# Reordering at two layer-internal hand-overs: the second pair of branch-gate reads on ScalarE, and the first RWKV head-pair preparation on VectorE

A Trainium2 kernel in raw Bass, reviewed for correctness before it was run.

## The reference

~~~python
import jax, jax.numpy as jnp
from jax import lax
import numpy as np
D_MODEL = 1024
BATCH = 1
SEQ = 256
DEPTH = 2
DEC_BATCH = 8
DEC_SEQ = 8
PAST_LEN = 2048
PAGE_SIZE = 128
A_HEADS = 8
A_HEAD_DIM = 64
A_WIDTH = A_HEADS * A_HEAD_DIM
DECAY_LORA = 64
AAA_LORA = 64
GATE_LORA = 128
A_PROJ = 3 * A_WIDTH + DECAY_LORA + AAA_LORA + GATE_LORA
B_BLOCKS = 8
B_WIDTH = 512
B_BLOCK = B_WIDTH // B_BLOCKS
CONV_W = 4
LRU_C = 8.0
C_HEADS = 4
C_KDIM = 128
C_VDIM = 128
C_KWIDTH = C_HEADS * C_KDIM
C_WIDTH = C_HEADS * C_VDIM
CHUNK = 64
N_IN = A_PROJ + 2 * B_WIDTH + 2 * C_KWIDTH + 2 * C_WIDTH + 3 * D_MODEL
D_FF = 2816
RMS_EPS = 1e-6
GN_EPS = 64e-5
kernel_name = 'hybrid_rwkv7_rglru_hgrn2_decode_step'
def rmsnorm(x, g):
    xf = x.astype(jnp.float32)
    y = xf * lax.rsqrt(jnp.mean(xf * xf, axis=-1, keepdims=True) + RMS_EPS)
    return (y * g.astype(jnp.float32)).astype(x.dtype)
def swiglu(x, wg, wu, wd):
    return (jax.nn.silu(x @ wg) * (x @ wu)) @ wd
def rwkv7_mixer(p, shift_prev, s0, mu, w0, w2, a0, a2, g2, k_k, k_a, r_k, ln_g, ln_b):
    f32 = jnp.float32
    bsz, t_len, _ = p.shape
    prev = jnp.concatenate([shift_prev[:, None, :].astype(p.dtype), p[:, :-1]], axis=1)
    xs = p + mu * (prev - p)
    r, k, v, w1, a1, g1 = jnp.split(xs, [A_WIDTH, 2 * A_WIDTH, 3 * A_WIDTH, 3 * A_WIDTH + DECAY_LORA, 3 * A_WIDTH + DECAY_LORA + AAA_LORA], axis=-1)
    w = -jax.nn.softplus(-(w0 + jnp.tanh(w1) @ w2).astype(f32)) - 0.5
    decay = jnp.exp(-jnp.exp(w))
    a = jax.nn.sigmoid((a0 + a1 @ a2).astype(f32))
    g = (jax.nn.sigmoid(g1) @ g2).astype(f32)
    hs = (bsz, t_len, A_HEADS, A_HEAD_DIM)
    hp = (A_HEADS, A_HEAD_DIM)
    r = r.astype(f32).reshape(hs)
    k = k.astype(f32).reshape(hs)
    v = v.astype(f32).reshape(hs)
    decay = decay.reshape(hs)
    a = a.reshape(hs)
    kk = k * k_k.astype(f32).reshape(hp)
    kk = kk / jnp.maximum(jnp.sqrt(jnp.sum(kk * kk, axis=-1, keepdims=True)), 1e-12)
    k = k * (1.0 + (a - 1.0) * k_a.astype(f32).reshape(hp))
    def step(s, inp):
        r_t, w_t, k_t, v_t, kk_t, b_t = inp
        s_kk = jnp.einsum('bhvk,bhk->bhv', s, -kk_t)
        s = s * w_t[:, :, None, :] + s_kk[..., None] * b_t[:, :, None, :] + v_t[..., None] * k_t[:, :, None, :]
        return s, jnp.einsum('bhvk,bhk->bhv', s, r_t)
    xs_t = tuple(jnp.moveaxis(z, 1, 0) for z in (r, decay, k, v, kk, kk * a))
    s_last, y = lax.scan(step, s0.astype(f32), xs_t)
    y = jnp.moveaxis(y, 0, 1)
    mean = jnp.mean(y, axis=-1, keepdims=True)
    var = jnp.mean(jnp.square(y - mean), axis=-1, keepdims=True)
    y = (y - mean) * lax.rsqrt(var + GN_EPS) * ln_g.astype(f32).reshape(hp) + ln_b.astype(f32).reshape(hp)
    y = y + jnp.sum(r * k * r_k.astype(f32), axis=-1, keepdims=True) * v
    out = (y.reshape(bsz, t_len, A_WIDTH) * g).astype(p.dtype)
    return out, p[:, -1], s_last
def _lin_combine(earlier, later):
    a1, b1 = earlier
    a2, b2 = later
    return a1 * a2, a2 * b1 + b2
def rglru_mixer(p, conv_prev, h0, conv_w, conv_b, wa, ba, wx, bx, lam):
    f32 = jnp.float32
    bsz, t_len, _ = p.shape
    xb, gb = jnp.split(p, [B_WIDTH], axis=-1)
    xpad = jnp.concatenate([conv_prev.astype(p.dtype), xb], axis=1)
    xc = conv_b
    for j in range(CONV_W):
        xc = xc + xpad[:, j:j + t_len] * conv_w[j]
    xh = xc.reshape(bsz, t_len, B_BLOCKS, B_BLOCK)
    r = jax.nn.sigmoid((jnp.einsum('btgi,gij->btgj', xh, wa).reshape(bsz, t_len, B_WIDTH) + ba).astype(f32))
    i = jax.nn.sigmoid((jnp.einsum('btgi,gij->btgj', xh, wx).reshape(bsz, t_len, B_WIDTH) + bx).astype(f32))
    log_a = -LRU_C * r * jax.nn.softplus(-lam.astype(f32))
    a = jnp.exp(log_a)
    b = jnp.sqrt(-jnp.expm1(2.0 * log_a)) * i * xc.astype(f32)
    a_cum, b_cum = lax.associative_scan(_lin_combine, (a, b), axis=1)
    h = a_cum * h0.astype(f32)[:, None, :] + b_cum
    out = (h * jax.nn.gelu(gb.astype(f32))).astype(p.dtype)
    return out, xpad[:, t_len:], h[:, -1]
def hgrn2_mixer(p, s0, lb, norm_g):
    f32 = jnp.float32
    bsz, t_len, _ = p.shape
    q, fz, iv, gz = jnp.split(p, [C_KWIDTH, 2 * C_KWIDTH, 2 * C_KWIDTH + C_WIDTH], axis=-1)
    q = jax.nn.silu(q.astype(f32)).reshape(bsz, t_len, C_HEADS, C_KDIM)
    f = lb + (1.0 - lb) * jax.nn.sigmoid(fz.astype(f32))
    logf = jnp.log(f).reshape(bsz, t_len, C_HEADS, C_KDIM)
    k = (1.0 - f).reshape(bsz, t_len, C_HEADS, C_KDIM)
    v = iv.astype(f32).reshape(bsz, t_len, C_HEADS, C_VDIM)
    c = min(CHUNK, t_len)
    n_chunks = -(-t_len // c)
    pad = n_chunks * c - t_len
    def to_chunks(z):
        z = jnp.pad(z, ((0, 0), (0, pad), (0, 0), (0, 0)))
        return z.reshape(bsz, n_chunks, c, C_HEADS, -1).transpose(1, 0, 3, 2, 4)
    mask = jnp.tril(jnp.ones((c, c), dtype=bool))
    def step(s, inp):
        q_c, lf_c, k_c, v_c = inp
        g_cum = jnp.cumsum(lf_c, axis=2)
        o_inter = jnp.einsum('bhtk,bhkv->bhtv', q_c * jnp.exp(g_cum), s)
        diff = g_cum[:, :, :, None, :] - g_cum[:, :, None, :, :]
        dec = jnp.exp(jnp.where(mask[:, :, None], diff, -jnp.inf))
        att = jnp.einsum('bhtk,bhsk,bhtsk->bhts', q_c, k_c, dec)
        o = o_inter + jnp.einsum('bhts,bhsv->bhtv', att, v_c)
        g_last = g_cum[:, :, -1:, :]
        s = jnp.exp(g_last)[:, :, 0, :, None] * s + jnp.einsum('bhsk,bhsv->bhkv', k_c * jnp.exp(g_last - g_cum), v_c)
        return s, o
    s_last, o = lax.scan(step, s0.astype(f32), tuple(to_chunks(z) for z in (q, logf, k, v)))
    o = o.transpose(1, 0, 3, 2, 4).reshape(bsz, n_chunks * c, C_HEADS, C_VDIM)[:, :t_len]
    o = o * lax.rsqrt(jnp.mean(o * o, axis=-1, keepdims=True) + RMS_EPS) * norm_g.astype(f32).reshape(C_HEADS, C_VDIM)
    out = (o.reshape(bsz, t_len, C_WIDTH) * jax.nn.silu(gz.astype(f32))).astype(p.dtype)
    return out, s_last
def token_mix(u, l, P, lb_l, s_rwkv, s_shift, s_lru, s_conv, s_hgrn):
    proj = u @ P['w_in'][l]
    pa, pb, pc, pg = jnp.split(proj, [A_PROJ, A_PROJ + 2 * B_WIDTH, A_PROJ + 2 * B_WIDTH + 2 * C_KWIDTH + 2 * C_WIDTH], axis=-1)
    oa, n_shift, n_rwkv = rwkv7_mixer(pa, s_shift, s_rwkv, P['rwkv_mu'][l], P['rwkv_w0'][l], P['rwkv_w2'][l], P['rwkv_a0'][l], P['rwkv_a2'][l], P['rwkv_g2'][l], P['rwkv_k_k'][l], P['rwkv_k_a'][l], P['rwkv_r_k'][l], P['rwkv_ln_g'][l], P['rwkv_ln_b'][l])
    ob, n_conv, n_lru = rglru_mixer(pb, s_conv, s_lru, P['lru_conv_w'][l], P['lru_conv_b'][l], P['lru_wa'][l], P['lru_ba'][l], P['lru_wx'][l], P['lru_bx'][l], P['lru_lam'][l])
    oc, n_hgrn = hgrn2_mixer(pc, s_hgrn, lb_l, P['hgrn_norm_g'][l])
    ga, gb, gc = jnp.split(jax.nn.sigmoid(pg), 3, axis=-1)
    merged = ga * (oa @ P['proj_a'][l]) + gb * (ob @ P['proj_b'][l]) + gc * (oc @ P['proj_c'][l])
    return merged @ P['w_out'][l], (n_rwkv, n_shift, n_lru, n_conv, n_hgrn)
def run_trunk(x, s_rwkv, s_shift, s_lru, s_conv, s_hgrn, P, lb):
    collected = ([], [], [], [], [])
    for l in range(DEPTH):
        h = swiglu(rmsnorm(x, P['ffn1_pre_g'][l]), P['ffn1_wg'][l], P['ffn1_wu'][l], P['ffn1_wd'][l])
        x = x + 0.5 * rmsnorm(h, P['ffn1_post_g'][l])
        m, new = token_mix(rmsnorm(x, P['mix_pre_g'][l]), l, P, lb[l], s_rwkv[l], s_shift[l], s_lru[l], s_conv[l], s_hgrn[l])
        x = x + rmsnorm(m, P['mix_post_g'][l])
        h = swiglu(rmsnorm(x, P['ffn2_pre_g'][l]), P['ffn2_wg'][l], P['ffn2_wu'][l], P['ffn2_wd'][l])
        x = x + 0.5 * rmsnorm(h, P['ffn2_post_g'][l])
        for lst, t in zip(collected, new):
            lst.append(t)
    dt = s_rwkv.dtype
    return x, tuple(jnp.stack(lst, axis=0).astype(dt) for lst in collected)
def setup_inputs(seed: int = 0) -> dict:
    key = jax.random.key(seed)
    ks = iter(jax.random.split(key, 80))
    f32 = jnp.float32
    def nrm(shape, scale):
        return scale * jax.random.normal(next(ks), shape, f32)
    def gain(shape):
        return 1.0 + nrm(shape, 0.05)
    def unif(shape, lo, hi):
        return jax.random.uniform(next(ks), shape, f32, lo, hi)
    D, L = D_MODEL, DEPTH
    inp = {}
    inp['x_prompt'] = nrm((BATCH, SEQ, D), 1.0)
    inp['x_sample'] = nrm((DEC_BATCH, DEC_SEQ, D), 1.0)
    inp['state_rwkv'] = nrm((L, DEC_BATCH, A_HEADS, A_HEAD_DIM, A_HEAD_DIM), 0.1)
    inp['state_shift'] = nrm((L, DEC_BATCH, A_PROJ), 1.0)
    inp['state_lru'] = nrm((L, DEC_BATCH, B_WIDTH), 0.5)
    inp['state_conv'] = nrm((L, DEC_BATCH, CONV_W - 1, B_WIDTH), 1.0)
    inp['state_hgrn'] = nrm((L, DEC_BATCH, C_HEADS, C_KDIM, C_VDIM), 0.5)
    inp['ffn1_pre_g'] = gain((L, D))
    inp['ffn1_post_g'] = gain((L, D))
    inp['ffn1_wg'] = nrm((L, D, D_FF), D ** -0.5)
    inp['ffn1_wu'] = nrm((L, D, D_FF), D ** -0.5)
    inp['ffn1_wd'] = nrm((L, D_FF, D), D_FF ** -0.5)
    inp['mix_pre_g'] = gain((L, D))
    inp['mix_post_g'] = gain((L, D))
    inp['w_in'] = nrm((L, D, N_IN), D ** -0.5)
    inp['rwkv_mu'] = unif((L, A_PROJ), 0.0, 1.0)
    inp['rwkv_w0'] = nrm((L, A_WIDTH), 0.5)
    inp['rwkv_w2'] = nrm((L, DECAY_LORA, A_WIDTH), 0.1)
    inp['rwkv_a0'] = nrm((L, A_WIDTH), 0.1)
    inp['rwkv_a2'] = nrm((L, AAA_LORA, A_WIDTH), 0.1)
    inp['rwkv_g2'] = nrm((L, GATE_LORA, A_WIDTH), GATE_LORA ** -0.5)
    inp['rwkv_k_k'] = 0.85 + nrm((L, A_WIDTH), 0.05)
    inp['rwkv_k_a'] = gain((L, A_WIDTH))
    inp['rwkv_r_k'] = nrm((L, A_HEADS, A_HEAD_DIM), 0.1)
    inp['rwkv_ln_g'] = gain((L, A_WIDTH))
    inp['rwkv_ln_b'] = nrm((L, A_WIDTH), 0.02)
    inp['lru_conv_w'] = nrm((L, CONV_W, B_WIDTH), 0.5)
    inp['lru_conv_b'] = nrm((L, B_WIDTH), 0.02)
    inp['lru_wa'] = nrm((L, B_BLOCKS, B_BLOCK, B_BLOCK), B_BLOCK ** -0.5)
    inp['lru_ba'] = nrm((L, B_WIDTH), 0.02)
    inp['lru_wx'] = nrm((L, B_BLOCKS, B_BLOCK, B_BLOCK), B_BLOCK ** -0.5)
    inp['lru_bx'] = nrm((L, B_WIDTH), 0.02)
    inp['lru_lam'] = unif((L, B_WIDTH), 2.0, 6.0)
    inp['hgrn_lb_logits'] = nrm((L, C_KWIDTH), 1.0)
    inp['hgrn_norm_g'] = gain((L, C_WIDTH))
    inp['proj_a'] = nrm((L, A_WIDTH, D), A_WIDTH ** -0.5)
    inp['proj_b'] = nrm((L, B_WIDTH, D), B_WIDTH ** -0.5)
    inp['proj_c'] = nrm((L, C_WIDTH, D), C_WIDTH ** -0.5)
    inp['w_out'] = nrm((L, D, D), D ** -0.5)
    inp['ffn2_pre_g'] = gain((L, D))
    inp['ffn2_post_g'] = gain((L, D))
    inp['ffn2_wg'] = nrm((L, D, D_FF), D ** -0.5)
    inp['ffn2_wu'] = nrm((L, D, D_FF), D ** -0.5)
    inp['ffn2_wd'] = nrm((L, D_FF, D), D_FF ** -0.5)
    return inp
def reference(x_prompt, x_sample, state_rwkv, state_shift, state_lru, state_conv, state_hgrn,
              ffn1_pre_g, ffn1_post_g, ffn1_wg, ffn1_wu, ffn1_wd,
              mix_pre_g, mix_post_g, w_in,
              rwkv_mu, rwkv_w0, rwkv_w2, rwkv_a0, rwkv_a2, rwkv_g2, rwkv_k_k, rwkv_k_a, rwkv_r_k, rwkv_ln_g, rwkv_ln_b,
              lru_conv_w, lru_conv_b, lru_wa, lru_ba, lru_wx, lru_bx, lru_lam,
              hgrn_lb_logits, hgrn_norm_g,
              proj_a, proj_b, proj_c, w_out,
              ffn2_pre_g, ffn2_post_g, ffn2_wg, ffn2_wu, ffn2_wd):
    P = {
        'ffn1_pre_g': ffn1_pre_g, 'ffn1_post_g': ffn1_post_g, 'ffn1_wg': ffn1_wg, 'ffn1_wu': ffn1_wu, 'ffn1_wd': ffn1_wd,
        'mix_pre_g': mix_pre_g, 'mix_post_g': mix_post_g, 'w_in': w_in,
        'rwkv_mu': rwkv_mu, 'rwkv_w0': rwkv_w0, 'rwkv_w2': rwkv_w2, 'rwkv_a0': rwkv_a0, 'rwkv_a2': rwkv_a2,
        'rwkv_g2': rwkv_g2, 'rwkv_k_k': rwkv_k_k, 'rwkv_k_a': rwkv_k_a, 'rwkv_r_k': rwkv_r_k,
        'rwkv_ln_g': rwkv_ln_g, 'rwkv_ln_b': rwkv_ln_b,
        'lru_conv_w': lru_conv_w, 'lru_conv_b': lru_conv_b, 'lru_wa': lru_wa, 'lru_ba': lru_ba,
        'lru_wx': lru_wx, 'lru_bx': lru_bx, 'lru_lam': lru_lam,
        'hgrn_norm_g': hgrn_norm_g,
        'proj_a': proj_a, 'proj_b': proj_b, 'proj_c': proj_c, 'w_out': w_out,
        'ffn2_pre_g': ffn2_pre_g, 'ffn2_post_g': ffn2_post_g, 'ffn2_wg': ffn2_wg, 'ffn2_wu': ffn2_wu, 'ffn2_wd': ffn2_wd,
    }
    lb_cum = jnp.cumsum(jax.nn.softmax(hgrn_lb_logits.astype(jnp.float32), axis=0), axis=0)
    lb = lb_cum - lb_cum[0]
    bp = x_prompt.shape[0]
    dt = state_rwkv.dtype
    y_prompt, p_st = run_trunk(
        x_prompt,
        jnp.zeros((DEPTH, bp, A_HEADS, A_HEAD_DIM, A_HEAD_DIM), dt),
        jnp.zeros((DEPTH, bp, A_PROJ), dt),
        jnp.zeros((DEPTH, bp, B_WIDTH), dt),
        jnp.zeros((DEPTH, bp, CONV_W - 1, B_WIDTH), dt),
        jnp.zeros((DEPTH, bp, C_HEADS, C_KDIM, C_VDIM), dt),
        P, lb)
    y_sample, s_st = run_trunk(x_sample, state_rwkv, state_shift, state_lru, state_conv, state_hgrn, P, lb)
    return (y_prompt, y_sample, p_st[0], p_st[1], p_st[2], p_st[3], p_st[4], s_st[0], s_st[1], s_st[2], s_st[3], s_st[4])
_drawn_inputs = setup_inputs
def setup_inputs(seed=0):
    import zlib
    import numpy as np
    out = dict(_drawn_inputs(seed))
    spreads = {}
    factors = {'rwkv_k_k': 4.31, 'lru_ba': 8.0, 'lru_bx': 7.509}
    for name, (base, spread) in spreads.items():
        noise = np.random.default_rng([zlib.crc32(name.encode()), seed]).standard_normal(out[name].shape)
        drawn = base * np.exp(spread * noise) if base else spread * noise
        out[name] = __import__('jax').numpy.asarray(drawn.astype(out[name].dtype))
    for name, factor in factors.items():
        out[name] = (out[name] * factor).astype(out[name].dtype)
    return out
~~~

## The kernel before

This version passed the check below.

Parts that the change does not touch are left out, as marked.

~~~python
from contextlib import ExitStack
import numpy as np
import concourse.bass as bass
from concourse import mybir
F32 = mybir.dt.float32
F32R = mybir.dt.float32r
U32 = mybir.dt.uint32
ALU = mybir.AluOpType
ACT = mybir.ActivationFunctionType
AX = mybir.AxisListType
P = 128
D = 1024
KD = D // P
L = 2
TP = 256
NB = 8
TS = 8
T = TP + NB * TS
DFF = 2816
KF = DFF // P
CH = 64
NCH = T // CH
HP = 4
BLK = 2048
EPS = 1e-6
GN_EPS = 64e-5
EM05 = float(np.exp(-0.5))
B_F1, B_A, B_B, B_C, B_G0, B_G1, B_PROJ, B_OUT, B_F2, NBLK = 0, 34, 42, 46, 54, 58, 66, 72, 76, 110
NFF = 2 * (B_A - B_F1)
Q_F1, Q_A, Q_B, Q_C, Q_G0, Q_G1, Q_PROJ, Q_OUT, Q_F2, NPAIR = 0, 26, 34, 38, 46, 50, 58, 70, 74, 100
PARAMS = [("ffn1_pre_g", 8), ("ffn1_post_g", 8), ("mix_pre_g", 8), ("mix_post_g", 8), ("ffn2_pre_g", 8),
# ... lines 32 to 34 left out
PCOL = {}
# ... lines 36 to 39 left out
NPARAM = _n
# ... lines 41 to 66 left out
CONST_AT = constants()[1]
NCONST = sum(w for _, w in CONST_AT.values())
def trunk(nc, xT, wstream, smallw, params, logits, consts, st_shift, st_rwkv, st_lru, st_conv, st_hgrn,
          yT, o_shift, o_rwkv, o_lru, o_conv, o_hgrn):
    ctx = ExitStack()
    with ctx:
        def sb(name, *shape):
            return ctx.enter_context(nc.sbuf_tensor(name, [P, *shape], F32))
        def shared(name, *shape, views=()):
            with ExitStack() as before:
                split = [before.enter_context(nc.sbuf_tensor(n, [P, *s], F32R)) for n, s in views]
            return sb(name, *shape), *split
        def sem(name):
            return ctx.enter_context(nc.semaphore(name))
# ... lines 81 to 102 left out
        E = sb("E", 5, NCH, P)
        YE = sb("YE", NCH, P)
# ... lines 105 to 128 left out
        gs, h32 = ov[:, 60:62, :], ov[:, 62:64, :]
        gate, pbc, oa, lo = ov[:, 0:24, :], ov[:, 24:48, :], ov[:, 48:52, :], ov[:, 52:64, :]
        ob, oc = pbc[:, 0:4, :], pbc[:, 8:12, :]
        pa = gate[:, 0:14, :]
        logd, cum, cumm, kk0, kp, bb, gam, igam, gamm = (gate[:, 14 + i, :] for i in range(9))
        xs, dd = pair[:, 0:3, :], pair[:, 3:6, :]
        kksq, rkr, nrm = (dd[:, i, :] for i in range(3))
# ... lines 136 to 161 left out
        XPW = 3 + TP + NB * (3 + TS)
# ... lines 163 to 166 left out
        dps = ctx.enter_context(nc.psum_tensor("dps", [P, 4, 512], F32))
        mx = ctx.enter_context(nc.psum_tensor("mx", [P, 4, 512], F32))
# ... lines 169 to 171 left out
        block_done proj_half x_new sq_ready hi_ready lo_ready uf_ready uh_ready sum_done rt_ready u_ready silu_ready h_ready
        lgexp_in lgexp_out zero_ready eps_ready pa_ready pbc_ready lora_in_ready lora_act_ready lora_done lora_ready
        kk0_ready kksq_ready kn_done norm_ready rkr_ready rk_done cum_ready cumm_ready gam_ready ve_ready
        e_ready abq_done abq_ready tok_done tok_ready ao_ready z_done z_ready pt_done t_ready
# ... lines 176 to 183 left out
        S = {n: sem(n) for n in names}
        w_loaded = [sem("w_loaded0"), sem("w_loaded1")]
        pair_free = [sem("pair_free0"), sem("pair_free1")]
        def pcol(name, i, n=1):
            a = PCOL[name]
# ... lines 189 to 282 left out
        def _(pe):
# ... lines 284 to 287 left out
            def pair_wait(l, qhalf, s):
                pe.wait_ge(pair_free[s], l * (NPAIR // 2) + qhalf + 1)
            def tiles(s, kt, width, src, half, cols=(0, 1), col0=0, fresh=None):
                w = raw[s][:, 0:kt * width].rearrange("p (k n) -> p k n", k=kt)
# ... lines 292 to 468 left out
            def hgrn_head(l, p):
                n = l * 4 + p
                SPAN = [(0, P), (P, 2 * P), (2 * P, T)]
# ... lines 472 to 521 left out
            with pe.Fori(0, L) as l:
# ... lines 523 to 530 left out
                pe.wait_ge(S["sw_loaded"], l * 16 + 16)
                pe.wait_ge(S["lora_act_ready"], l + 1)
                for kind in range(3):
                    if kind:
                        pe.wait_ge(S["lora_ready"], l * 3 + kind)
                    a, b, which = ((0, CH, 0), (CH, P, 0), (0, P, 1))[kind]
                    src = kp if kind == 2 else bb
# ... lines 538 to 546 left out
                rwkv_pair(l, HP - 1, False)
                dense(l, B_G0, Q_G0, 1)
                pe.wait_ge(S["xc_ready"], l + 1)
                for kind in range(2):
# ... lines 551 to 554 left out
                    m.then_inc(S["lg_done"], 1)
                dense(l, B_G0 + 2, Q_G0 + 2, 1)
                with pe.Fori(0, 4) as p:
                    hgrn_head(l, p)
# ... lines 559 to 577 left out
        def _(act):
# ... lines 579 to 594 left out
            def read_squared(l, j, s, k):
                wait_block(act, l, j)
                src = dps[:, 2 * s:2 * s + 2, 0:T]
                fn(sq[:, k:k + 2, :], src, ACT.Square).then_inc(S["sq_ready"], 1)
                fn(ho[:, k:k + 2, :], src, ACT.Copy).then_inc(pair_free[s], 1)
            def split_hi(l, i, j, s, f):
                act.wait_ge(w_loaded[s], (l * (NBLK // 2) + i + ((0, B_F2)[f] + j) // 2) * 16 + 16)
                wait_block(act, l, i * 2 + ((0, B_F2)[f] + j - 2))
                fn(whi[s][:, :], raw[s][:, :], ACT.Copy).then_inc(S["hi_ready"], 1)
            def read_pair(l, j, s, dst, f, n=2):
                wait_block(act, l, j)
                return fn(dst, dps[:, 2 * s:2 * s + n, 0:T], f)
            def ffn(l, b, f):
# ... lines 608 to 614 left out
                with act.Fori(0, KF // 2) as i:
                    act.wait_ge(S["h_ready"], l * 22 + i + (11 * f + 1))
                    read_pair(l, i * 2 + b, 0, gs[:, :, :], ACT.Silu).then_inc(pair_free[0], 1)
                    for s in range(2):
                        split_hi(l, i, 2 + s, s, f)
# ... lines 620 to 640 left out
            def rwkv_pair(l, p, more):
                n = l * HP + p
                act.wait_ge(S["tok_done"], n * 3 + 1)
                fn(btok[:, :, :], chunks(mx23[:, 0:640]), ACT.Copy).then_inc(S["tok_ready"], 1)
                act.wait_ge(S["tok_done"], n * 3 + 2)
                fn(ktok[:, :, :], chunks(mx01[:, 0:640]), ACT.Copy).then_inc(S["tok_ready"], 1)
                act.wait_ge(S["tok_done"], n * 3 + 3)
                fn(vtok[:, :, :], chunks(mx[:, 2, 0:T]), ACT.Copy).then_inc(S["tok_ready"], 1)
                for li in range(1, 6):
                    nch = NCH if li <= 2 else NCH - 1
                    act.wait_ge(S["z_done"], n * 6 + (li + 1))
                    fn(zs[:, 0:nch, :], mx01[:, 0:nch * P].rearrange("p (c s) -> p c s", c=nch), ACT.Copy)\
                        .then_inc(S["z_ready"], 1)
                    if li == 2:
                        read_pair(l, p * 2 + B_C, 0, tiles_at(pbc, p * 4 + 8, 2), ACT.Copy).then_inc(pair_free[0], 1)
                    if li == 3 and more:
                        key_square(n + 1)
                    if li == 4 and more:
                        key_norm(n + 1)
                if more:
                    decays(n + 1)
                act.wait_ge(S["yt_done"], n + 1)
                fn(y_, mx[:, 3, 0:T], ACT.Copy).then_inc(S["yt_ready"], 1)
                act.wait_ge(S["dev_ready"], n + 1)
                fn(ysq, dev, ACT.Square).then_inc(S["devsq_ready"], 1)
                act.wait_ge(S["var_done"], n + 1)
                fn(sd, mx[:, 3, 0:T], ACT.Sqrt, scale=1.0 / CH, bias=epst[:, 1:2]).then_inc(S["sd_ready"], 1)
                read_pair(l, p * 2 + (B_C + 1), 1, tiles_at(pbc, p * 4 + 10, 2), ACT.Copy).then_inc(pair_free[1], 1)
            def head_functions(l, p):
                for dst, t in ((sgq, 8), (sgf, 12), (sgz, 20)):
                    fn(dst, tile_at(pbc, p + t), ACT.Sigmoid)
                fn(hv, tile_at(pbc, p + 16), ACT.Copy).then_inc(S["hsig_ready"], 1)
            def hgrn_head(l, p, more):
                n = l * 4 + p
                act.wait_ge(S["ht_done"], n * 2 + 1)
                fn(vt3[:, 0:2, :], mx[:, 2, 0:2 * P].rearrange("p (c v) -> p c v", c=2), ACT.Copy)
                fn(vt3[0:CH, 2, :], mx[0:CH, 2, 2 * P:3 * P], ACT.Copy).then_inc(S["ht_ready"], 1)
                if more:
                    act.wait_ge(S["hq_ready"], n + 1)
                    head_functions(l, p + 1)
                act.wait_ge(S["ht_done"], n * 2 + 2)
                fn(kt3[:, 0:2, :], mx[:, 3, 0:2 * P].rearrange("p (c v) -> p c v", c=2), ACT.Copy)
                fn(kt3[0:CH, 2, :], mx[0:CH, 3, 2 * P:3 * P], ACT.Copy).then_inc(S["ht_ready"], 1)
                act.wait_ge(S["o_done"], n + 1)
                fn(osb, mx[:, 3, 0:T], ACT.Copy)
                fn(osq, mx[:, 3, 0:T], ACT.Square).then_inc(S["osq_ready"], 1)
                act.wait_ge(S["om_done"], n + 1)
                fn(hrt, mx[:, 2, 0:T], ACT.Sqrt, scale=1.0 / P, bias=epst[:, 0:1]).then_inc(S["osd_ready"], 1)
                for s in range(2):
                    read_pair(l, p * 2 + (B_G1 + s), s, tiles_at(gate, p * 4 + 8 + 2 * s, 2), ACT.Sigmoid)\
                        .then_inc(pair_free[s], 1)
            with act.Fori(0, L) as l:
                ffn(l, B_F1, 0)
                act.wait_ge(S["prm_ready"], l + 1)
                norm(l, 2)
                fn(spc[:, 0, :], pcol("lru_lam", 0, 4), ACT.Abs)
                act.drain()
                fn(spc[:, 1, :], spc[:, 0, :], ACT.Exp, scale=-1.0)
                act.drain()
                fn(spc[:, 2, :], spc[:, 1, :], ACT.Ln, bias=1.0).then_inc(S["spln_ready"], 1)
                with act.Fori(0, 3) as i:
                    for s in range(2):
                        read_pair(l, i * 2 + (B_A + s), s, tiles_at(pa, i * 4 + 2 * s, 2), ACT.Copy)\
                            .then_inc(pair_free[s], 1)
                for s in range(2):
                    read_pair(l, B_A + 6 + s, s, pa[:, 12 + s:13 + s, :], ACT.Copy, n=1).then_inc(pair_free[s], 1)
                act.drain().then_inc(S["pa_ready"], 1)
                act.wait_ge(S["lora_in_ready"], l + 1)
                fn(bb[0:CH, :], xs[0:CH, 0, :], ACT.Tanh)
                fn(bb[CH:P, :], xs[CH:P, 0, :], ACT.Copy)
                fn(kp, xs[:, 1, :], ACT.Sigmoid).then_inc(S["lora_act_ready"], 1)
                for s in range(2):
                    read_pair(l, B_B + s, s, pbc[:, 2 * s:2 * s + 2, :], ACT.Copy).then_inc(pair_free[s], 1)
                for kind in range(3):
                    act.wait_ge(S["lora_done"], l * 3 + (kind + 1))
                    for j in range(4):
                        dst, src = lo[:, 4 * kind + j, :], mx[:, j, 0:T]
                        if kind < 2:
                            m = fn(dst, src, ACT.Sigmoid, bias=pcol(("rwkv_w0", "rwkv_a0")[kind], j))
                        else:
                            m = fn(dst, src, ACT.Copy)
                    m.then_inc(S["lora_ready"], 1)
                for s in range(2):
                    read_pair(l, B_B + 2 + s, s, pbc[:, 4 + 2 * s:6 + 2 * s, :], ACT.Copy).then_inc(pair_free[s], 1)
                key_square(l * HP)
                decays(l * HP)
                key_norm(l * HP)
                with act.Fori(0, HP - 1) as p:
                    rwkv_pair(l, p, True)
                rwkv_pair(l, HP - 1, False)
                act.drain().then_inc(S["pbc_ready"], 1)
                act.wait_ge(S["oa_ready"], l * 4 + 5)
                fn(lge, pbc[:, 4:8, :], ACT.Gelu_apprx_tanh)
                for s in range(2):
                    read_pair(l, B_G0 + s, s, gate[:, 2 * s:2 * s + 2, :], ACT.Sigmoid).then_inc(pair_free[s], 1)
                for kind in range(2):
                    act.wait_ge(S["lg_done"], l * 2 + (kind + 1))
                    for j in range(4):
                        m = fn((lr, li)[kind][:, j, :], mx[:, j, 0:T], ACT.Sigmoid,
                               bias=pcol(("lru_ba", "lru_bx")[kind], j))
                    m.then_inc(S["lgate_ready"], 1)
                for s in range(2):
                    read_pair(l, B_G0 + 2 + s, s, gate[:, 4 + 2 * s:6 + 2 * s, :], ACT.Sigmoid)\
                        .then_inc(pair_free[s], 1)
                act.wait_ge(S["lam_ready"], l + 1)
                for j in range(4):
                    fn(la[:, j, :], lr[:, j, :], ACT.Exp, scale=spc[:, 4, j:j + 1])
                for j in range(4):
                    m = fn(lth[:, j, :], lr[:, j, :], ACT.Tanh, scale=spc[:, 5, j:j + 1])
                m.then_inc(S["a_ready"], 1)
                act.wait_ge(S["b2_ready"], l + 1)
                fn(lth, lb_, ACT.Sqrt).then_inc(S["bs_ready"], 1)
                act.wait_ge(S["ob_ready"], l + 1)
                head_functions(l, 0)
                with act.Fori(0, 3) as p:
                    hgrn_head(l, p, True)
                hgrn_head(l, 3, False)
                for j in range(4):
                    read_squared(l, B_OUT + j, j % 2, 2 * j)
                root(l, 3)
                ffn(l, B_F2, 1)
        @block.vector
        def _(dve):
            def tt(out, a, b, op):
                return nc.vector.tensor_tensor(out, a, b, op)
            def mul(out, a, b):
                return nc.vector.tensor_tensor(out, a, b, ALU.mult)
            def stt(out, in0, scalar, in1, op0, op1):
                return nc.vector.scalar_tensor_tensor(out=out, in0=in0, scalar=scalar, in1=in1, op0=op0, op1=op1)
            def ts(out, in0, s1, op0, s2=None, op1=None):
                if op1 is None:
                    return nc.vector.tensor_scalar(out, in0, s1, None, op0)
                return nc.vector.tensor_scalar(out, in0, s1, s2, op0, op1)
            fence = dve.drain
            dve.sem_inc(S["x_new"], 4)
            dve.sem_inc(S["lo_ready"], 2)
            dve.sem_inc(S["h_ready"], 1)
            dve.sem_inc(S["oa_ready"], 1)
            dve.sem_inc(S["oc_ready"], 1)
            dve.sem_inc(pair_free[0], 1)
            dve.sem_inc(pair_free[1], 1)
            nc.vector.memset(epst[:, 0:1], EPS).then_inc(S["eps_ready"], 1)
            nc.vector.memset(epst[:, 1:2], GN_EPS).then_inc(S["eps_ready"], 1)
            nc.vector.memset(E[:, :, :, :], 0.0).then_inc(S["zero_ready"], 1)
            nc.vector.memset(YE[:, :, :], 0.0).then_inc(S["zero_ready"], 1)
            dve.wait_ge(S["const_loaded"], 16)
            dve.wait_ge(S["lg_loaded"], 16)
            dve.wait_ge(S["prm_loaded"], 16)
            tt(lgt[:, 2, :], lg[:, 0, :], lg[:, 1, :], ALU.max)
            fence()
            for i in range(L):
                m = tt(lgt[:, i, :], lg[:, i, :], lgt[:, 2, :], ALU.subtract)
            m.then_inc(S["lgexp_in"], 1)
            dve.wait_ge(S["lgexp_out"], 1)
            tt(lgt[:, 0, :], lgt[:, 2, :], lgt[:, 3, :], ALU.add)
            fence()
            nc.vector.reciprocal(lgt[:, 1, :], lgt[:, 0, :])
            nc.vector.memset(lbt[:, 0, :], 0.0)
            fence()
            mul(lbt[:, 1, :], lgt[:, 3, :], lgt[:, 1, :])
            dve.wait_ge(S["x_loaded"], 16)
            fence()
            def norm_in(l, idx, gname, split=False):
                dve.wait_ge(S["rt_ready"], l * 6 + (idx + 1))
                nc.vector.reciprocal(rs[:, :], rt[:, :])
                fence()
                def low(j):
                    k = slice(2 * j, 2 * j + 2)
                    dve.wait_ge(S["uh_ready"], l * 8 + (idx + j + 1))
                    tt(ul[:, k, :], u[:, k, :], uh[:, k, :].bitcast(F32), ALU.subtract).then_inc(S["u_ready"], 1)
                for j in range(4):
                    for k in (2 * j, 2 * j + 1):
                        m = stt(u[:, k, :], x[:, k, :], pcol(gname, k), rs[:, :], ALU.mult, ALU.mult)
                    m.then_inc(S["uf_ready" if split else "u_ready"], 1)
                    if split and j:
                        low(j - 1)
                if split:
                    low(3)
            def norm_out(l, idx, gname, step):
                dve.wait_ge(S["rt_ready"], l * 6 + (idx + 1))
                nc.vector.reciprocal(rs[:, :], rt[:, :])
                fence()
                for j in range(4):
                    for k in (2 * j, 2 * j + 1):
                        stt(ho[:, k, :], ho[:, k, :], pcol(gname, k), rs[:, :], ALU.mult, ALU.mult)
                    fence()
                    k = slice(2 * j, 2 * j + 2)
                    stt(x[:, k, :], ho[:, k, :], step, x[:, k, :], ALU.mult, ALU.add).then_inc(S["x_new"], 1)
            def ffn(l, b, f):
                names = (("ffn1_pre_g", "ffn1_post_g"), ("ffn2_pre_g", "ffn2_post_g"))[f]
                q = (Q_F1, Q_F2)[f]
                def split_lo(i, j, s):
                    dve.wait_ge(S["hi_ready"], l * NFF + i * 2 + (B_A * f + j + 1))
                    tt(wlo[s][:, :], raw[s][:, :], whi[s][:, :].bitcast(F32), ALU.subtract).then_inc(S["lo_ready"], 1)
                for s in range(2):
                    split_lo(0, s, s)
                norm_in(l, 4 * f, names[0], split=True)
                with dve.Fori(0, KF // 2) as i:
                    split_lo(i, 2, 0)
                    dve.wait_ge(pair_free[0], l * (NPAIR // 2) + i + (q // 2 + 2))
                    wait_block(dve, l, i * 2 + (b + 1))
                    mul(h32, dps[:, 2:4, 0:T], gs[:, :, :]).then_inc(pair_free[1], 1)
                    fence()
                    nc.vector.tensor_copy(tiles_at(hfh, i * 2, 2), h32)
                    fence()
                    tt(tiles_at(hfl, i * 2, 2), h32, tiles_at(hfh, i * 2, 2).bitcast(F32), ALU.subtract)
                    dve.drain().then_inc(S["h_ready"], 1)
                    split_lo(i, 3, 1)
                for j in range(2, 12):
                    split_lo(0, KF + j, j % 2)
                norm_out(l, 4 * f + 1, names[1], 0.5)
            def token_shift(l, src, k0, nk, strided, parts=(0, 1)):
                mu0 = PCOL["rwkv_mu"]
# ... lines 854 to 879 left out
            r_, k_, v_ = (xs[:, i, :] for i in range(3))
            def prepare(l, p, step):
                n = l * HP + p
                a_ = tile_at(lo, p + 4)
                if step == 0:
                    token_shift(l, pa, 0, 3, p, parts=(0,))
                elif step == 1:
                    token_shift(l, pa, 0, 3, p, parts=(1,))
                    fence()
                    mul(kk0, k_, pcol("rwkv_k_k", p).to_broadcast([P, T])).then_inc(S["kk0_ready"], 1)
                elif step == 2:
                    ts(logd, tile_at(lo, p), -EM05, ALU.mult)
                    ts(bb, a_, 1.0, ALU.subtract, pcol("rwkv_k_a", p), ALU.mult)
# ... lines 893 to 895 left out
                    fence()
                elif step == 3:
                    tt(cumm, cum, logd, ALU.subtract).then_inc(S["cumm_ready"], 1)
                    stt(rkr, r_, pcol("rwkv_r_k", p), kp, ALU.mult, ALU.mult).then_inc(S["rkr_ready"], 1)
                elif step == 4:
                    dve.wait_ge(S["rk_done"], n + 1)
                    mul(tile_at(oa, p), mx[:, 1, 0:T], v_)
# ... lines 903 to 920 left out
            def rwkv_pair(l, p, more):
# ... lines 922 to 934 left out
                if more:
                    prepare(l, p + 1, 0)
                dve.wait_ge(S["z_done"], n * 6 + 1)
                tt(tinv, identb, chunks(mx01[:, 0:640]), ALU.subtract).then_inc(S["t_ready"], 1)
                for li in range(1, 6):
# ... lines 940 to 944 left out
                    if more:
                        if li == 1:
                            dve.wait_ge(S["ve_ready"], n + 1)
                        prepare(l, p + 1, li)
                    dve.wait_ge(S["pt_done"], n * 5 + li)
                    if nt:
# ... lines 951 to 1073 left out
                fence()
                tt(lbs, lbs, h0, ALU.add)
                fence()
                for k in range(4):
                    nc.vector.tensor_tensor_scan(lr[:, k, :], la[:, k, :], lb_[:, k, :], 0.0, ALU.mult, ALU.add)
                fence()
                nc.vector.tensor_copy(lru_out[:, :, 0:1], lr[:, :, TP - 1:TP])
                nc.vector.tensor_copy(lru_out[:, :, 1:NB + 1],
                                      lr[:, :, TP:T].rearrange("p k (b n) -> p k b n", b=NB)[:, :, :, TS - 1])\
                    .then_inc(S["lru_out_ready"], 1)
                mul(ob, lr, lge).then_inc(S["ob_ready"], 1)
                nc.vector.tensor_copy(lbc[:, 1, :], tile_at(lbt, l))
                fence()
                ts(lbc[:, 0, :], lbc[:, 1, :], -1.0, ALU.mult, 1.0, ALU.add)
                fence()
            def hgrn_head(l, p):
                n = l * 4 + p
                dve.wait_ge(S["hsig_ready"], n + 1)
                mul(hq, sgq, tile_at(pbc, p + 8))
                ts(hf, sgf, lbc[:, 0, :][:, bass.ds(p, 1)], ALU.mult, lbc[:, 1, :][:, bass.ds(p, 1)], ALU.add)
                mul(gzs, sgz, tile_at(pbc, p + 20))
                nc.vector.memset(suf, 1.0)
                nc.vector.memset(att, 0.0)
                fence()
                nc.vector.tensor_copy(pre, hf)
                ts(hk, hf, -1.0, ALU.mult, 1.0, ALU.add).then_inc(S["hq_ready"], 1)
                def keep(mask, bank, small=True):
                    mask = mask.bitcast(U32)
                    nc.vector.copy_predicated(att[:, 0:TP].rearrange("p (c t) -> p c t", c=2),
                                              mask.unsqueeze(1).to_broadcast([P, 2, P]),
                                              mx[:, bank, 0:TP].rearrange("p (c t) -> p c t", c=2))
                    if small:
                        nc.vector.copy_predicated(att[0:CH, TP:T], mask[0:CH, 0:CH], mx[0:CH, bank, TP:T])
                def factors(li):
                    h = 1 << li
                    e = T if li < 3 else TP
                    def part(v, which):
                        return v[:, 0:e].rearrange("p (n w) -> p n w", w=2 * h)[:, :, which * h:which * h + h]
                    def edge(v, which):
                        last = v[:, 0:e].rearrange("p (n w) -> p n w", w=2 * h)[:, :, which * h + h - 1:which * h + h]
                        return last.to_broadcast([P, e // (2 * h), h])
                    fence()
                    mul(part(qps[li % 2], 1), part(hq, 1), part(pre, 1))
                    mul(part(kss[li % 2], 0), part(hk, 0), part(suf, 0)).then_inc(S["qk_ready"], 1)
                    mul(part(suf, 0), part(suf, 0), edge(pre, 1))
                    fence()
                    mul(part(pre, 1), part(pre, 1), edge(pre, 0))
                factors(0)
                wait_apart(dve, "att_done", n * 8 + 1)
                keep(ident, 0)
                for li in range(7):
                    if li < 6:
                        factors(li + 1)
                    else:
                        fence()
                        mul(kss[1], hk, suf).then_inc(S["hkt_ready"], 1)
                        mul(qps[1], hq, pre)
                    wait_apart(dve, "att_done", n * 8 + (li + 2))
                    keep(level[:, li, :], (li + 1) % 2, li < 3)
                fence()
                dve.wait_ge(S["hs_free"], n + 1)
                dve.wait_ge(S["ht_ready"], n * 2 + 1)
                mul(hvb[0:CH, :, :], vt3[0:CH, 2, :].unsqueeze(1).to_broadcast([CH, NB, P]),
                    mask_b[0:CH, :].unsqueeze(2).to_broadcast([CH, NB, P])).then_inc(S["hb_ready"], 1)
                glast = pre[:, TP:T].rearrange("p (b t) -> p b t", b=NB)[:, :, TS - 1:TS]
                dve.wait_ge(S["hs_loaded"], n * 16 + 16)
                mul(hsn[:, :, :], hs[:, :, :], glast.to_broadcast([P, NB, P]))
                dve.wait_ge(S["hst1_done"], n + 1)
                nc.vector.tensor_copy(hst[:, 0, :], mx[:, 2, 0:P])
                fence()
                stt(hst[:, 1, :], hst[:, 0, :], pre[:, TP - 1:TP], mx[:, 2, P:2 * P], ALU.mult, ALU.add)\
                    .then_inc(S["hst1_ready"], 1)
                dve.wait_ge(S["hst_done"], n + 1)
                tt(hsn[:, :, :], hsn[:, :, :], streams(mx01), ALU.add).then_inc(S["hsn_ready"], 1)
                dve.wait_ge(S["osd_ready"], n + 1)
                nc.vector.reciprocal(hrs, hrt)
                fence()
                mul(osb, osb, hrs)
                fence()
                stt(tile_at(oc, p), osb, pcol("hgrn_norm_g", p), gzs, ALU.mult, ALU.mult).then_inc(S["oc_ready"], 1)
                fence()
            with dve.Fori(0, L) as l:
                nc.vector.tensor_copy(prm[:, :], tile_at(prm_all, l)).then_inc(S["prm_ready"], 1)
                ffn(l, B_F1, 0)
                norm_in(l, 2, "mix_pre_g")
                ts(spc[:, 3, :], pcol("lru_lam", 0, 4), -1.0, ALU.mult, 0.0, ALU.max)
                fence()
                dve.wait_ge(S["spln_ready"], l + 1)
                tt(spc[:, 3, :], spc[:, 3, :], spc[:, 2, :], ALU.add)
                fence()
                ts(spc[:, 4, :], spc[:, 3, :], -8.0, ALU.mult)
                ts(spc[:, 5, :], spc[:, 3, :], 8.0, ALU.mult).then_inc(S["lam_ready"], 1)
                dve.wait_ge(S["pa_ready"], l + 1)
                dve.wait_ge(S["shift_loaded"], l * 16 + 16)
                token_shift(l, pa, 12, 2, None).then_inc(S["lora_in_ready"], 1)
                dve.wait_ge(S["shift_free"], l + 1)
                nc.vector.tensor_copy(shift_out[:, :, 0:1], pa[:, :, TP - 1:TP])
                nc.vector.tensor_copy(shift_out[:, :, 1:NB + 1],
                                      pa[:, :, TP:T].rearrange("p k (b n) -> p k b n", b=NB)[:, :, :, TS - 1])\
                    .then_inc(S["shift_out_ready"], 1)
                wait_apart(dve, "lora_ready", l * 3 + 3)
                for step in range(6):
                    prepare(l, 0, step)
                dve.wait_ge(S["gam_ready"], l * HP + 1)
                for kind, a, b in ((0, kksq, gamm), (1, r_, gam), (2, bb, igam), (3, kp, igam)):
                    for h in range(2):
                        m = half(kind, h, a, b)
                m.then_inc(S["e_ready"], 1)
                masks(l, 0, range(NCH))
                with dve.Fori(0, HP - 1) as p:
                    rwkv_pair(l, p, True)
                rwkv_pair(l, HP - 1, False)
                rglru(l)
                with dve.Fori(0, 4) as p:
                    hgrn_head(l, p)
                dve.wait_ge(S["hs_free"], l * 4 + 5)
                for br in range(3):
                    for s in range(2):
                        for half in range(2):
                            if half:
                                wait_block(dve, l, B_PROJ + 2 * br + s)
                            else:
                                dve.wait_ge(S["proj_half"], l * 6 + (2 * br + s + 1))
                            k = 4 * s + 2 * half
                            dst = merged[:, k:k + 2, :] if br == 0 else xs[:, 0:2, :]
                            mul(dst, dps[:, 2 * half:2 * half + 2, 0:T], gate[:, 8 * br + k:8 * br + k + 2, :])\
                                .then_inc(pair_free[half], 1)
                            if br:
                                fence()
                                m = tt(merged[:, k:k + 2, :], merged[:, k:k + 2, :], xs[:, 0:2, :], ALU.add)
                                fence()
                m.then_inc(S["merged_ready"], 1)
                norm_out(l, 3, "mix_post_g", 1.0)
                ffn(l, B_F2, 1)
def tiles_first(a, n):
    a = a.reshape(a.shape[0], n, P, *a.shape[2:])
    return np.moveaxis(a, 2, 1)
def weight_blocks(w, k_parts, width, l):
    w = w[l].reshape(w.shape[1] // P, P, w.shape[2])
    out = []
    for c in range(0, w.shape[2], width):
        k = 0
        for kt in k_parts:
            part = np.moveaxis(w[k:k + kt, :, c:c + width], 0, 1).reshape(P, -1)
            blk = np.zeros((P, BLK), np.float32)
            blk[:, :part.shape[1]] = part
            out.append(blk)
            k += kt
    return out
def kernel(**inputs):
    import concourse.bacc as _bacc
    from concourse.bass_utils import run_bass_kernel_spmd as _run
    I = {k: np.asarray(v) for k, v in inputs.items()}
    blocks = []
    for l in range(L):
        for f in ("ffn1", "ffn2"):
            g, u_ = (weight_blocks(I[f"{f}_w{c}"], [KD], 256, l) for c in "gu")
            ff = [b for two in zip(g, u_) for b in two] + weight_blocks(I[f"{f}_wd"], [8, 8, 6], 256, l)
            if f == "ffn1":
                blocks += ff
                w = I["w_in"]
                blocks += weight_blocks(w[:, :, 0:1536], [KD], 256, l)
                blocks += weight_blocks(w[:, :, 1536:1792], [KD], P, l)
                blocks += weight_blocks(w[:, :, 1792:], [KD], 256, l)
                for name in "abc":
                    blocks += weight_blocks(I[f"proj_{name}"], [4], 512, l)
                blocks += weight_blocks(I["w_out"], [KD], 256, l)
            else:
                blocks += ff
    arrays = {"wstream": np.stack(blocks)}
    small = np.zeros((L, P, 4, 512), np.float32)
    small[:, 0:64, 0], small[:, 64:128, 0], small[:, :, 1] = I["rwkv_w2"], I["rwkv_a2"], I["rwkv_g2"]
    for i, name in enumerate(("lru_wa", "lru_wx")):
        for g in range(8):
            r = 64 * (g % 2)
            small[:, r:r + 64, 2 + i, 64 * g:64 * g + 64] = I[name][:, g]
    arrays["smallw"] = small
    arrays["params"] = np.concatenate([tiles_first(I[n].reshape(L, w * P), w) for n, w in PARAMS], 2)
    arrays["logits"] = np.moveaxis(I["hgrn_lb_logits"].reshape(L, 4, P), 2, 0)
    arrays["consts"] = constants()[0]
    rows = np.concatenate([I["x_prompt"].reshape(TP, D), I["x_sample"].reshape(T - TP, D)], 0)
    arrays["xT"] = np.moveaxis(rows.T.reshape(KD, P, T), 1, 0)
    arrays["st_shift"] = tiles_first(np.moveaxis(I["state_shift"], 1, 2), 14)
    arrays["st_lru"] = tiles_first(np.moveaxis(I["state_lru"], 1, 2), 4)
    conv = np.moveaxis(I["state_conv"], 3, 1)
    arrays["st_conv"] = tiles_first(conv, 4).reshape(L, P, 4, NB * 3)
    rw = I["state_rwkv"].reshape(L, NB, HP, 2, 64, 64)
    arrays["st_rwkv"] = rw.transpose(0, 2, 3, 5, 1, 4).reshape(L * HP, P, NB, 64)
    arrays["st_hgrn"] = I["state_hgrn"].transpose(0, 2, 3, 1, 4).reshape(L * 4, P, NB, P)
    outs = {"yT": (P, KD, T), "o_shift": (L, P, 14, NB + 1), "o_rwkv": (L * HP, P, NB + 1, 64),
            "o_lru": (L, P, 4, NB + 1), "o_conv": (L, P, 4, (NB + 1) * 3), "o_hgrn": (L * 4, P, NB + 1, P)}
    nc = _bacc.Bacc("TRN2", target_bir_lowering=False, num_devices=1)
    arrays = {k: np.ascontiguousarray(v) for k, v in arrays.items()}
    args = {k: nc.dram_tensor(f"in_{k}", v.shape, F32, kind="ExternalInput").ap() for k, v in arrays.items()}
    args.update({k: nc.dram_tensor(f"out_{k}", s, F32, kind="ExternalOutput").ap() for k, s in outs.items()})
    trunk(nc, **args)
    r = _run(nc, [{f"in_{k}": v for k, v in arrays.items()}], core_ids=[0]).results[0]
    y = np.moveaxis(r["out_yT"], 0, 1).reshape(D, T).T
    shift = np.moveaxis(r["out_o_shift"], 1, 2).reshape(L, 1792, NB + 1).transpose(0, 2, 1)
    rwkv = r["out_o_rwkv"].reshape(L, HP, 2, 64, NB + 1, 64).transpose(0, 4, 1, 2, 5, 3)
    rwkv = rwkv.reshape(L, NB + 1, 8, 64, 64)
    lru = np.moveaxis(r["out_o_lru"], 1, 2).reshape(L, 512, NB + 1).transpose(0, 2, 1)
# ... lines 1276 to 1283 left out
~~~

## The change

ScalarE reaches the RG-LRU exponentials, tanhs and square root sooner, because the sigmoid reads of gate blocks `B_G0 + 2` and `B_G0 + 3` now come after `bs_ready` instead of before `lam_ready`. VectorE no longer idles through all three LoRA products. It computes the shifted differences for head pair 0 at once, finishes the shifted r, k, v and `kk0` when ScalarE has taken the LoRA inputs out of `xs`, and waits for `lora_ready` only before the steps that use the LoRA results.

~~~diff
--- before.py
+++ after.py
@@ -738,19 +738,19 @@
                     for j in range(4):
                         m = fn((lr, li)[kind][:, j, :], mx[:, j, 0:T], ACT.Sigmoid,
                                bias=pcol(("lru_ba", "lru_bx")[kind], j))
                     m.then_inc(S["lgate_ready"], 1)
-                for s in range(2):
-                    read_pair(l, B_G0 + 2 + s, s, gate[:, 4 + 2 * s:6 + 2 * s, :], ACT.Sigmoid)\
-                        .then_inc(pair_free[s], 1)
                 act.wait_ge(S["lam_ready"], l + 1)
                 for j in range(4):
                     fn(la[:, j, :], lr[:, j, :], ACT.Exp, scale=spc[:, 4, j:j + 1])
                 for j in range(4):
                     m = fn(lth[:, j, :], lr[:, j, :], ACT.Tanh, scale=spc[:, 5, j:j + 1])
                 m.then_inc(S["a_ready"], 1)
                 act.wait_ge(S["b2_ready"], l + 1)
                 fn(lth, lb_, ACT.Sqrt).then_inc(S["bs_ready"], 1)
+                for s in range(2):
+                    read_pair(l, B_G0 + 2 + s, s, gate[:, 4 + 2 * s:6 + 2 * s, :], ACT.Sigmoid)\
+                        .then_inc(pair_free[s], 1)
                 act.wait_ge(S["ob_ready"], l + 1)
                 head_functions(l, 0)
                 with act.Fori(0, 3) as p:
                     hgrn_head(l, p, True)
@@ -1170,10 +1170,13 @@
                 nc.vector.tensor_copy(shift_out[:, :, 0:1], pa[:, :, TP - 1:TP])
                 nc.vector.tensor_copy(shift_out[:, :, 1:NB + 1],
                                       pa[:, :, TP:T].rearrange("p k (b n) -> p k b n", b=NB)[:, :, :, TS - 1])\
                     .then_inc(S["shift_out_ready"], 1)
-                wait_apart(dve, "lora_ready", l * 3 + 3)
-                for step in range(6):
+                prepare(l, 0, 0)
+                dve.wait_ge(S["lora_act_ready"], l + 1)
+                prepare(l, 0, 1)
+                dve.wait_ge(S["lora_ready"], l * 3 + 3)
+                for step in range(2, 6):
                     prepare(l, 0, step)
                 dve.wait_ge(S["gam_ready"], l * HP + 1)
                 for kind, a, b in ((0, kksq, gamm), (1, r_, gam), (2, bb, igam), (3, kp, igam)):
                     for h in range(2):
~~~

## The check

The check is the build for the chip, then a run in the instruction-level simulator with its race detector on. The run must end, and the outputs must be finite and agree with the reference within bounds. The ways it can end:

A. it passes
B. a data race: two accesses to the same memory (SBUF, PSUM or DRAM) that nothing orders, a PSUM bank conflict among them
C. a semaphore race: a wait that different increments can meet, or an increment or clear that is not ordered with a wait and can change what the wait sees
D. deadlock or hang: instructions wait on each other for ever, whether the build finds the cycle, the simulator stops, or the run times out
E. NaN or inf turns up in an output or on the way
F. wrong values: finite, but they differ from the reference by more than the check allows
G. a read of memory that was never written or still holds another tile's data, or an access out of bounds
H. the build refuses the kernel: no space, an operand or instruction that the hardware rules do not allow, or a check of the builder such as low-precision accumulation
I. the chip stops the program with an error

## The review, before the run

**1. `xs` on VectorE against ScalarE (highest risk).** ScalarE reads `xs[0:CH, 0, :]`, `xs[CH:P, 0, :]` and `xs[:, 1, :]` for Tanh, Copy and Sigmoid. `prepare(l, 0, 1)` now overwrites `xs[:, 0:3, :]` before the LoRA products finish. The guard is `dve.wait_ge(S["lora_act_ready"], l + 1)`. That semaphore rises on the Sigmoid, the last of the three in-order reads, once per layer, so the count is exact. PE waits on the same value; a second waiter changes nothing.

Step 0 runs before that wait, so it must not touch `xs`. Inside `rwkv_pair`, step 0 for pair p+1 runs while pair p's `v_` is still needed. Only step 1 is preceded by `dve.wait_ge(S["ve_ready"], n + 1)`. So part 0 writes `dd` alone.

**2. `dd`.** The LoRA `token_shift(l, pa, 12, 2, None)` used `dd[:, 0:2]`; step 0 rewrites `dd[:, 0:3]`. This is a same-engine write after read, a pattern already present unfenced in `factors` (`suf` is read, then updated). The step 0 to step 1 read after write needs a drain. The old loop ran steps 0 and 1 back to back and passed, so the drain lies inside `token_shift`. ScalarE's later write of `kksq`, which is `dd[:, 0]`, waits for `kk0_ready`, which follows the fence in step 1.

**3. `kk0`, `bb`, `kp`.** These are gate tiles 17, 19 and 18. Step 1 writes only tile 17, while ScalarE writes `bb` and `kp` and PE reads them. Step 2 is the first DVE write of `bb` and the first read of `lo`. It stays behind `lora_ready >= l*3+3`, the third of three increments per layer. That implies PE finished kind 2 and ScalarE read all of `mx`.

**4. `wait_apart` became `dve.wait_ge`.** The helper's body is not visible, so this place deserves the least trust. If it adds a drain, nothing needs it here. Before step 0 nothing freshly written by DVE is read: `pa` comes from ScalarE behind `pa_ready`, and the shift state from DMA behind `shift_loaded`. Before step 2 the old code had no drain either. A plain wait straight before step 1 has a precedent in `rwkv_pair`.

**5. Moved gate reads.** `wait_block` still guards the `dps` read, and `pair_free[s]` still rises once per s in the same order, so PE's cumulative waits keep their meaning. PE cannot overwrite `dps` early; it only waits longer. Banks 0–1 and 2–3 are held until their own release.

`gate[:, 4:8, :]` was live from the old, earlier point to the merge, so `la`, `lth` and `lb_` cannot alias it. Buffers dying there, such as `pa`, are dead even longer. The DVE merge reads come after `hsig_ready`, which ScalarE raises after these writes.

**6. Deadlock.** The delayed `pair_free` now needs `b2_ready`, which DVE gives from `lgate_ready` and `a_ready`. `lgate_ready` needs `lg_done`, which PE issues before `dense(l, B_G0 + 2, ...)`. No visible line makes DVE's RG-LRU wait on a block after `B_G0 + 3`. On the other side, `lora_act_ready` needs `lora_in_ready`, raised before step 0. No cycle was found. Part of the RG-LRU code and the DMA queues are hidden, which leaves a little doubt.

**7. Other checks.** `mx` is untouched by steps 0 and 1; step 4 still waits for `rk_done`. `kk0_ready` simply arrives earlier; ScalarE consumes it in the old place with n + 1. `pair[:, 2]` and `pair[:, 5]` are first touched earlier than before; an unseen alias is possible, but FFN and previous-layer users finish before `pa_ready`. Arithmetic, shapes, dtypes and initialisation do not change. Function grouping on ScalarE affects table loads only.

Chances: A 82%, B 7%, C 2%, D 4%, E 0.5%, F 2.5%, G 0.5%, H 1%, I 0.5%.

Forecast: A.

## The result

The version failed with a data race.

~~~text
RaceCondition: Single-core race (core 0)
WRITE(tmp) without proper synchronization with prior op READ(tmp) which is DVE instruction #126, but this WRITE is only synchronized with DVE instructions through #125.
Prior Instruction I-4368 : DVE TensorTensor out=[dt.float32@tmp_set:[[4160, 128], [1, 640]]] in=[dt.float32@tmp_set+960:[[4160, 128], [1, 640]], dt.float32@ov_set+3840:[[20480, 128], [1, 640]]] op=AluOpType.add  update:S[lora_in_ready]++1
Current Instruction I-4372 : DVE TensorTensor out=[dt.float32@tmp_set+961:[[4160, 128], [320, 3], [1, 255]]] in=[dt.float32@ov_set:[[20480, 128], [1280, 3], [1, 255]], dt.float32@ov_set+1:[[20480, 128], [1280, 3], [1, 255]]] op=AluOpType.subtract 
~~~

## The repair

A later version passed the same check. Against the failing version:

~~~diff
--- before.py
+++ after.py
@@ -1165,18 +1165,19 @@
                 ts(spc[:, 5, :], spc[:, 3, :], 8.0, ALU.mult).then_inc(S["lam_ready"], 1)
                 dve.wait_ge(S["pa_ready"], l + 1)
                 dve.wait_ge(S["shift_loaded"], l * 16 + 16)
                 token_shift(l, pa, 12, 2, None).then_inc(S["lora_in_ready"], 1)
                 dve.wait_ge(S["shift_free"], l + 1)
                 nc.vector.tensor_copy(shift_out[:, :, 0:1], pa[:, :, TP - 1:TP])
                 nc.vector.tensor_copy(shift_out[:, :, 1:NB + 1],
                                       pa[:, :, TP:T].rearrange("p k (b n) -> p k b n", b=NB)[:, :, :, TS - 1])\
                     .then_inc(S["shift_out_ready"], 1)
+                fence()
                 prepare(l, 0, 0)
                 dve.wait_ge(S["lora_act_ready"], l + 1)
                 prepare(l, 0, 1)
                 dve.wait_ge(S["lora_ready"], l * 3 + 3)
                 for step in range(2, 6):
                     prepare(l, 0, step)
                 dve.wait_ge(S["gam_ready"], l * HP + 1)
                 for kind, a, b in ((0, kksq, gamm), (1, r_, gam), (2, bb, igam), (3, kp, igam)):
                     for h in range(2):
~~~

## Why

**The two instructions.** The prior one, I-4368, is the last addition of `token_shift(l, pa, 12, 2, None).then_inc(S["lora_in_ready"], 1)`. It writes `tmp_set` at 0, which is `xs[:, 0:2, :]`. It reads `tmp_set+960`, and 960 = 3 × 320, so this is `dd[:, 0:2, :]`, because `dd` is `pair[:, 3:6, :]`. Its other input is `ov_set+3840` = 12 × 320, tile 12 of `pa`. The update of `lora_in_ready` confirms the match.

The current one, I-4372, writes three runs of 255 elements from `tmp_set+961` in steps of 320, which is `dd[:, 0:3, 1:256]`. Its inputs start at `ov_set` in steps of 1280 = 4 × 320: tiles 0, 4 and 8 of `pa`. That is `token_shift(l, pa, 0, 3, p, parts=(0,))` with p = 0, called by the new `prepare(l, 0, 0)`.

**The overlap.** I-4368 reads offsets 960 to 1599. I-4372 writes 961–1215, 1281–1535 and 1601–1855. The first two runs lie inside the range read, so 510 elements per partition are written while the read of them counts as unfinished. It is a write after a read on one engine.

**What stands between them.** There are `dve.wait_ge(S["shift_free"], l + 1)` and the two copies into `shift_out`. There is no drain and no wait that follows from `lora_in_ready`. The message says the same: the reader is DVE instruction #126, and the write is ordered only through #125.

**Why the earlier version was ordered.** Every step of `prepare` came after a wait for `lora_ready` at `l * 3 + 3`. ScalarE executes `act.wait_ge(S["lora_in_ready"], l + 1)` before it gives any of that layer's `lora_ready` increments. The wait therefore implied that the addition was complete, whether or not `wait_apart` drains. The change puts step 0 before both `lora_act_ready` and `lora_ready`, the two waits that carry this order.

**The repair.** The one added line, `fence()`, is `dve.drain` just before `prepare(l, 0, 0)`. It makes VectorE finish the addition, with its reads of `dd`, before step 0 writes `dd`. It adds a real order in the program, so it is a cure in the checker's model and not a mask. Moving the `lora_act_ready` wait above step 0 should also order the pair, at the price of the early start (not run).

**What has nothing to do with it.** The repair leaves the moved reads of gate blocks `B_G0 + 2 + s` on ScalarE, the `lora_act_ready` guard before step 1, and the plain `dve.wait_ge` in place of `wait_apart`. The repaired version passes with all three.

**What is not settled.** The body of `token_shift` is left out; its operations are read from the message. In `factors`, the product into `kss` reads `part(suf, 0)` and the next instruction overwrites it without a fence, and that passed. There the read and the write have the same access pattern; here they differ in start and shape. Whether this difference is the checker's criterion is not shown.

## On a chip

Harm on a chip looks unlikely but is not shown: the two copies into `shift_out` stand between the read and the write. The Trainium skill's page "VectorE: DVE Perf Modes" reports stale data for a same-engine read after write with nothing between, and says one intervening VectorE instruction removes it. It measures no write after read between two instructions, so the objection may be the checker's alone.

## The review in hindsight

The review found the right buffer and let it go: "step 0 rewrites `dd[:, 0:3]`. This is a same-engine write after read, a pattern already present unfenced in `factors`". The assumption was that one passing unfenced case licenses all of them. In `factors` the read and the write use the same slice, `part(suf, 0)`. Here a call over two tiles is followed by a call over three strided tiles, so the patterns differ, and the visible calls show that.

The kernel also had a precedent the other way. In the merge loop, `tt(merged[:, k:k + 2, :], ...)` reads `xs[:, 0:2, :]`, and a `fence()` comes before the next trip writes `xs` again.

The second slip is in point 4: "If it adds a drain, nothing needs it here. Before step 0 nothing freshly written by DVE is read". Only reads after writes were considered there, and only the helper's possible drain. The wait itself was an order: `lora_ready` follows ScalarE's wait for `lora_in_ready`, which the addition raises. Asking what the moved wait had ordered for VectorE's own earlier instructions would have left the `dd` pair with no drain and no ordering wait between.

The analysis of `xs`, the gate reads and the `pair_free` counts agrees with the repaired version, which keeps those parts and passes.

## What to carry to other kernels

When code moves ahead of a wait, list every earlier instruction that the wait ordered, the same engine's own included: a wait on another engine's answer can be the only thing that closes a read of a scratch buffer. Check writes after reads as well as reads after writes, and put a drain between two conflicting uses of one scratch buffer on one engine when no wait implies that the first has finished. An unfenced case that passes elsewhere is no licence, least of all where the access patterns differ.
